# A change to a kernel

A Trainium2 kernel in raw Bass. Each change is traced through the code before it is run; then its result is given, and at the end why.

## The inputs

From the reference program:

~~~python
D_MODEL = 1024
BATCH = 1
SEQ = 512
DEPTH = 1
DEC_BATCH = 8
DEC_SEQ = 8
PAST_LEN = 4096
PAGE_SIZE = 128
POOL_WIDTH = D_MODEL // 2
POOL_WINDOWS = (2, 4, 8, 16)
N_POOL_GROUPS = len(POOL_WINDOWS)
POOL_GROUP = POOL_WIDTH // N_POOL_GROUPS
POOL_HIST = max(POOL_WINDOWS) - 1
N_HEADS = 8
HEAD_DIM = 64
ATTN_WIDTH = N_HEADS * HEAD_DIM
MOBA_BLOCK = 256
MOBA_TOPK = 3
Q_BLOCK = 128
ATTN_SCALE = HEAD_DIM ** -0.5
MIX_IN = POOL_WIDTH + 3 * ATTN_WIDTH
MIX_WIDTH = POOL_WIDTH + ATTN_WIDTH
N_GROUPS = 4
EXPERTS_PER_GROUP = 8
N_EXPERTS = N_GROUPS * EXPERTS_PER_GROUP
EXPERT_TOPK = 2
D_FF_EXPERT = D_MODEL // 2
ROW_BLOCK = 128
EPS = 1e-6
kernel_name = 'hymba_pool_moba_hmoe_step'
_drawn_inputs = setup_inputs
def setup_inputs(seed: int = 0) -> dict:
    key = jax.random.key(seed)
    ks = jax.random.split(key, 32)
    f32 = jnp.float32
    D = D_MODEL
    n_pages = PAST_LEN // PAGE_SIZE
    n_used = DEC_BATCH * n_pages
    n_phys = n_used + max(1, n_used // 4)
    def nrm(k, shape, scale):
        return jax.random.normal(k, shape, f32) * scale
    return {
        'x_prompt': nrm(ks[0], (BATCH, SEQ, D), 1.0),
        'x_sample': nrm(ks[1], (DEC_BATCH, DEC_SEQ, D), 1.0),
        'cache_k': nrm(ks[2], (DEPTH, n_phys, PAGE_SIZE, N_HEADS, HEAD_DIM), 1.0),
        'cache_v': nrm(ks[3], (DEPTH, n_phys, PAGE_SIZE, N_HEADS, HEAD_DIM), 1.0),
        'state_pool': nrm(ks[4], (DEPTH, DEC_BATCH, POOL_HIST, POOL_WIDTH), 1.0),
        'page_table': jax.random.permutation(ks[5], n_phys)[:n_used].reshape(DEC_BATCH, n_pages).astype(jnp.int32),
        'c_prompt': nrm(ks[6], (BATCH, D), 1.0),
        'c_sample': nrm(ks[7], (DEC_BATCH, D), 1.0),
        'w_ada': nrm(ks[8], (DEPTH, D, 6 * D), 0.5 * D ** -0.5),
        'b_ada': nrm(ks[9], (DEPTH, 6 * D), 0.01),
        'g_attn_norm': 1.0 + nrm(ks[10], (DEPTH, D), 0.02),
        'w_in': nrm(ks[11], (DEPTH, D, MIX_IN), D ** -0.5),
        'g_q': 1.0 + nrm(ks[12], (DEPTH, HEAD_DIM), 0.02),
        'g_k': 1.0 + nrm(ks[13], (DEPTH, HEAD_DIM), 0.02),
        'w_pool': nrm(ks[14], (DEPTH, N_POOL_GROUPS, POOL_GROUP, POOL_GROUP), POOL_GROUP ** -0.5),
        'pool_scale': 1.0 + nrm(ks[15], (DEPTH, POOL_WIDTH), 0.02),
        'w_out': nrm(ks[16], (DEPTH, MIX_WIDTH, D), MIX_WIDTH ** -0.5),
        'g_ffn_norm': 1.0 + nrm(ks[17], (DEPTH, D), 0.02),
        'w_group': nrm(ks[18], (DEPTH, D, N_GROUPS), D ** -0.5),
        'b_group': nrm(ks[19], (DEPTH, N_GROUPS), 0.01),
        'w_expert': nrm(ks[20], (DEPTH, D, N_EXPERTS), D ** -0.5),
        'b_expert': nrm(ks[21], (DEPTH, N_EXPERTS), 0.01),
        'w_gate': nrm(ks[22], (DEPTH, N_EXPERTS, D, D_FF_EXPERT), D ** -0.5),
        'w_up': nrm(ks[23], (DEPTH, N_EXPERTS, D, D_FF_EXPERT), D ** -0.5),
        'w_down': nrm(ks[24], (DEPTH, N_EXPERTS, D_FF_EXPERT, D), D_FF_EXPERT ** -0.5),
    }
def setup_inputs(seed=0):
    import zlib
    import numpy as np
    out = dict(_drawn_inputs(seed))
    spreads = {}
    factors = {'cache_v': 3.164,
     'b_ada': 3.716,
     'g_attn_norm': 2.992,
     'g_q': 8.0,
     'g_k': 2.809,
     'pool_scale': 8.0,
     'g_ffn_norm': 5.665,
     'b_group': 8.0,
     'b_expert': 31.433}
    for name, (base, spread) in spreads.items():
        noise = np.random.default_rng([zlib.crc32(name.encode()), seed]).standard_normal(out[name].shape)
        drawn = base * np.exp(spread * noise) if base else spread * noise
        out[name] = jnp.asarray(drawn.astype(out[name].dtype))
    for name, factor in factors.items():
        out[name] = (out[name] * factor).astype(out[name].dtype)
    return out
~~~

## The kernel

This version passes the check below. Parts that the changes do not touch are left out, as marked.

~~~python
import concourse.bass as bass
from concourse import mybir
from contextlib import ExitStack
import numpy as np
D = 1024
NP, NB, NQ = 512, 8, 8
NS = NB * NQ
NT = NP + NS
KT = D // 128
NSEQ = 1 + NB
PW, AW, HD, NH = 512, 512, 64, 8
HIST = 15
PAST, PAGE, BLK, TOPK = 4096, 128, 256, 3
NBLK = PAST // BLK
CH = 512
NCH = PAST // CH
PPC = CH // PAGE
NE, FF = 32, 512
RB = 64
MAXBLK = NE + 2 * NT // RB
NOV = MAXBLK - NE
TT = (NT + 127) // 128
EPS = 1e-6
OFF = -1e30
FLOOR = -3e38
U = 4096
US = HIST + NQ
KVS = 6
UW = HIST + NP + NB * US
def const_layout():
    at, out = 0, {}
    for name, width in (("ident", 128), ("sel", NSEQ), ("heads", 128), ("before", 128), ("causal", NP),
                        ("jbias", BLK), ("blockoff", NBLK), ("newbias", NB // 2 * NS), ("iota", 64),
                        ("share", 4 * 16), ("valid", TT), ("payload", TT * 2), ("thr", 9),
                        ("slopes", NH), ("eps", 1), ("two", NOV // 2), ("ovid", NOV), ("half", 1), ("dump", 1)):
        out[name] = (at, width)
        at += width
    return out, at
def build_kernel(nc, d, o):
    f32, i32, u32 = mybir.dt.float32, mybir.dt.int32, mybir.dt.uint32
    ALU, ACT, AX = mybir.AluOpType, mybir.ActivationFunctionType, mybir.AxisListType
    ds = bass.ds
    ctx = ExitStack()
    with ctx:
        def sb(name, shape, dt=f32):
            return ctx.enter_context(nc.sbuf_tensor(name, shape, dt))
        def sem(name):
            return ctx.enter_context(nc.semaphore(name))
        ring = sb("ring", [128, 6 * U])
        wbuf = sb("wbuf", [128, U])
        xP = wbuf[:, :].rearrange("p (k t) -> p k t", k=KT)
        uxr = sb("uxr", [128, 4 * UW])
# ... lines 53 to 55 left out
        hP, hS = sb("hP", [128, KT, NP]), sb("hS", [128, KT, NS])
# ... lines 57 to 63 left out
        L = big[:, 0:PAST + 128]
        PT = [big[:, PAST + 128 + 512 * i:PAST + 128 + 512 * (i + 1)] for i in range(3)]
# ... lines 66 to 69 left out
        CL, CW = const_layout()
        cst = sb("cst", [128, CW])
        C = {n: cst[:, a:a + w] for n, (a, w) in CL.items()}
# ... lines 73 to 77 left out
        coef = part[:, 256:256 + KT * NSEQ].rearrange("p (k s) -> p k s", s=NSEQ)
# ... lines 79 to 109 left out
        B = [ctx.enter_context(nc.psum_tensor(f"bank{i}", [128, 512], f32)) for i in range(8)]
        h2d = nc.dram_tensor("h2d", (2 * NT, 512), f32, kind="Internal").ap()
        y2 = nc.dram_tensor("y2", (4 * NT, 512), f32, kind="Internal").ap()
# ... lines 113 to 134 left out
        def kv_region(x):
            r_ = x % KVS
            if r_ < 4 or x >= 4 * NCH * 2:
                return ring[:, r_ * 2048:(r_ + 1) * 2048]
            return wbuf[:, (r_ - 4) * 2048:(r_ - 3) * 2048]
        def k_at(x):
            return kv_region(x).rearrange("p (g j s) -> p g j s", g=PPC, j=4)
        def v_at(x):
            return kv_region(x).rearrange("p (g n) -> p g n", g=PPC)
        wo = [ring[:, i * U:(i + 1) * U].rearrange("p (k n) -> p k n", k=4) for i in (4, 3)]
        eslot = [[ring[:, i * U:(i + 1) * U] for i in three] for three in ((1, 2, 0), (5, 3, 4))]
        def chain(eng, sm, start=0):
            n = [0]
            def then(ins):
                n[0] += 1
                ins.then_inc(sm, 1)
                eng.wait_ge(sm, start + n[0])
            return then, n
# ... lines 153 to 161 left out
        def cut(n):
            a = at[0]
            at[0] += n
            assert at[0] <= 2048
            return rs[:, a:a + n]
# ... lines 167 to 201 left out
        def mo(n):
            a = o_[0]
            o_[0] += n
            assert o_[0] <= PAST + 128 + 33 * 64
            return big[:, a:a + n]
        Xg = [mo(512) for _ in range(2)]
        XT = [mo(512) for _ in range(2)]
# ... lines 209 to 217 left out
        NJ = 10
# ... lines 219 to 223 left out
        def sp_pages(ap):
            return nc.values_load_multi_w_load_instructions(
                ap, engines=(mybir.EngineType.SP,), min_val=0, max_val=d["v"].shape[0] - 1,
                skip_runtime_bounds_check_because="a page table names pages of the pool")[1]
# ... lines 228 to 236 left out
        def _(sp):
# ... lines 238 to 241 left out
            sp.dma_start(cst[:, :], d["consts"]).then_inc(s["small"], 16)
            sp.dma_start(wbuf[:, :], d["xP"]).then_inc(s["x_in"], 16)
            sp.dma_start(uxr[:, NT:NT + KT * NS], d["xS"]).then_inc(s["x_in"], 16)
            w_ada, w_in = d["w_ada"], d["w_in"]
# ... lines 246 to 254 left out
            def late_ada(x):
                if x not in late_load:
                    return
                j = late_load.index(x)
                if j in (0, 2):
                    sp.wait_ge(s["zP"], 4 if j == 0 else 8)
                else:
                    sp.wait_ge(s["ada_part"], 4 + late_before[j])
                i = late_slot[j]
                sp.dma_start(ring[:, i * U:(i + 1) * U], w_ada[4 + j]).then_inc(slot_full[i], 16)
            def pair_loads(pr):
                for y in range(4 * NCH):
# ... lines 267 to 271 left out
                    if x == 4:
                        sp.wait_ge(s["h_scaled"], 1 + KT)
                    if x == 64:
                        sp.wait_ge(s["zP"], 12)
# ... lines 276 to 289 left out
                    if x == 68:
                        sp.dma_start(wbuf[:, :], d["xP"]).then_inc(s["xP_back"], 16)
                    if x == 74:
                        sp.wait_ge(s["ypool_out"], 4)
# ... lines 294 to 306 left out
            def load_expert(e, p, blk=None):
                for i, w in enumerate((wg, wu, wd)):
                    if blk is not None:
                        sp.wait_ge(s[("gate_done", "gate_up", "down")[i]], blk + 1)
                    sp.dma_start(eslot[p][i], w[ds(e, 1), :, :].rearrange("a q n -> (a q) n")).then_inc(e_full[p][i], 16)
# ... lines 312 to 346 left out
            for t in range(TT - 1):
                sp.wait_ge(s["final"], NJ + KT * (t + 1))
                sp.dma_start(yT[:, :, 128 * t:128 * t + 128], xP[:, :, 128 * t:128 * t + 128]).then_inc(s["stored"], 16)
            sp.wait_ge(s["final"], NJ + KT * (TT - 1) + 2)
            sp.dma_start(yT[:, :, NP:NT], xS[:, :, :]).then_inc(s["stored"], 16)
# ... lines 352 to 357 left out
        def _(pool):
# ... lines 359 to 363 left out
            pool.wait_ge(s["zeroed"], 3)
            pool.wait_ge(s["h_scaled"], 1 + KT)
            pool.memset(uX[:, :, 0:HIST], 0.0).then_inc(s["zeroed"], 1)
            pool.wait_ge(s["zeroed"], 4)
# ... lines 368 to 393 left out
            for k in range(KT):
                pool.wait_ge(s["h_scaled2"], k + 1)
                pool.tensor_scalar(hP[:, k, :], hP[:, k, :], modT[:, 3 * KT + k, 0:1], None, ALU.add).then_inc(s["h2_ready"], 1)
            pool.wait_ge(s["mixS"], 1)
            pool.tensor_scalar(spread_last[:, 0:64], C["iota"], 2.0, C["half"], ALU.mult, ALU.add).then_inc(s["placed"], 1)
# ... lines 399 to 405 left out
            def gather(p):
                pool.indirect_dma_start(Xg[p], None, h2d, bass.IndirectOffsetOnAxis(gix[p][:, :], 0),
                                        bounds_check=2 * NT - 1, oob_is_err=False).then_inc(gathered[p], 16)
            def stage(dst, column, at):
                pool.sem_inc(s["settle"], 1)
                pool.tensor_copy(dst, column).then_inc(s["list_staged"], 1)
                pool.wait_ge(s["list_staged"], at)
# ... lines 413 to 427 left out
                pool.wait_ge(s["x_turned"], 2 * i + p + 2)
                pool.sem_inc(s["settle"], 1)
                gather(q)
                if last:
                    return
                pool.wait_ge(y_scat[p], 16 * i + 16)
                stage(six[p][:, :], tblS[:, 1, ds(2 * i + p, 1)], 4 * i + (2 * p + 5))
                pool.wait_ge(s["y_out"], 2 * i + p + 3)
                pool.wait_ge(y_scat[1 - p], 16 * i + 16 * (p + 1))
                pool.sem_inc(s["settle"], 1)
                pool.indirect_dma_start(y2, bass.IndirectOffsetOnAxis(six[p][:, :], 0), Yo[p], None,
                                        bounds_check=4 * NT - 1, oob_is_err=False)\
                    .then_inc(y_scat[p], 16)
            pool.wait_ge(s["filled"], 32)
            with pool.Fori(0, n_last) as i:
                for p in range(2):
                    pool_expert(i, p, False)
            pool.tensor_copy(last_two[:, 0:1], tblS[:, 0, ds(2 * n_last + 1, 1)]).then_inc(s["last_spread"], 1)
            pool.tensor_copy(last_two[:, 1:2], wtab[:, ds(2 * n_last + 1, 1)]).then_inc(s["last_spread"], 1)
            pool_expert(n_last, 0, False)
            pool_expert(n_last, 1, True)
        def norm_roots(act, sq_s, sum_s, root_s):
            for k in range(KT):
                act.activation(sq[:, k, 0:NP], xP[:, k, :], ACT.Square)
                act.activation(sq[:, k, NP:NT], xS[:, k, :], ACT.Square).then_inc(sq_s, 1)
            act.wait_ge(sum_s, 2)
            act.activation(rstd[:, 0:NP], B[4][:, :], ACT.Sqrt, scale=1.0 / D, bias=C["eps"])
            act.activation(rstd[:, NP:NT], B[5][:, 0:NS], ACT.Sqrt, scale=1.0 / D, bias=C["eps"]).then_inc(root_s, 1)
        def norm_shift(act, scaled_s, ready_s, shift):
            for k in range(KT):
                act.wait_ge(scaled_s, k + 2)
                act.activation(hP[:, k, :], hP[:, k, :], ACT.Identity, bias=modT[:, shift * KT + k, 0:1])\
                    .then_inc(ready_s, 1)
        def norm_pe(pe, sq_s, sum_s):
            for k in range(KT):
                pe.wait_ge(sq_s, k + 1)
                p_ = pe.matmul(B[4][:, :], ones[:, :], sq[:, k, 0:NP], start=k == 0, stop=k == KT - 1)
                s_ = pe.matmul(B[5][:, 0:NS], ones[:, :], sq[:, k, NP:NT], start=k == 0, stop=k == KT - 1)
            p_.then_inc(sum_s, 1)
            s_.then_inc(sum_s, 1)
        def norm_coef(dve, then, g, scale):
            then(dve.scalar_tensor_tensor(coef, modT[:, scale * KT:(scale + 1) * KT, :], 1.0,
                                          g.unsqueeze(2).to_broadcast([128, KT, NSEQ]), ALU.add, ALU.mult))
        def norm_scale(dve, then, scaled_s, rP, rS, shift):
            h4_ = hS[:, :, :].rearrange("p k (b q) -> p k b q", b=NB)
            then(dve.tensor_tensor(h4_, xS.rearrange("p k (b q) -> p k b q", b=NB),
                                   coef[:, :, 1:NSEQ].unsqueeze(3).to_broadcast([128, KT, NB, NQ]), ALU.mult))
            then(dve.tensor_tensor(hS[:, :, :], hS[:, :, :], rS.unsqueeze(1).to_broadcast([128, KT, NS]), ALU.mult))
            dve.tensor_tensor(h4_, h4_, modT[:, shift * KT:(shift + 1) * KT, 1:NSEQ].unsqueeze(3)
                              .to_broadcast([128, KT, NB, NQ]), ALU.add).then_inc(scaled_s, 1)
            for k in range(KT):
                dve.scalar_tensor_tensor(hP[:, k, :], xP[:, k, :], coef[:, k, 0:1], rP,
                                         ALU.mult, ALU.mult).then_inc(scaled_s, 1)
        pieces = [(qS[:, :, :].rearrange("p j t -> p (j t)"), 0), (kS[:, :, :].rearrange("p j t -> p (j t)"), 1)]
        pieces += [(qP[:, m, :], 0) for m in range(4)] + [(kP[:, m, :], 1) for m in range(4)]
        hsq = [vP[:, 0, 0:256], vP[:, 1, 0:256]] + [vP[:, m, :] for m in range(4)]
        hsq += [ring[:, 4 * U + 512 * m:4 * U + 512 * (m + 1)] for m in range(4)]
        hrt = [vP[:, 2, 0:256], vP[:, 3, 0:256]] + hsq[2:]
        square_at = {28: (2, 3), 32: (4, 5), 46: (6, 7), 48: (8, 9)}
        sum_at = {30: (2, 3), 34: (4, 5), 50: (6, 7), 52: (8, 9)}
        root_at = {31: (2, 3), 35: (4, 5), 51: (6, 7), 53: (8, 9)}
        norm_at = {38: 2, 39: 3, 40: 4, 41: 5, 55: 6, 56: 7, 57: 8, 58: 9}
        hbank = [B[3], B[2], B[5], B[3], B[7], B[3], B[5], B[7], B[5], B[3]]
        pool_at = {16: 0, 18: 1, 20: 2, 24: 3}
        pairs = [(j, i) for j in range(4) for i in range(4)]
        zbank = [B[6], B[5], B[6], B[5]]
        z_at = {1: (0, 2), 3: (0, 3), 6: (1, 0), 11: (1, 1), 15: (1, 2), 17: (1, 3), 26: (2, 0), 35: (2, 1),
                37: (2, 2), 39: (2, 3), 47: (3, 0), 55: (3, 1), 58: (3, 2), 59: (3, 3)}
        ypool_at = {63: 0, 64: 1, 65: 2, 66: 3}
        step_at = {g: x for x, g in enumerate((68, 69, 70, 71, 72, 73, 74, 75, 76, 77, 78, 80, 81, 82, 83, 84, 86, 87, 88, 89, 90,
                                               91, 92, 93, 95, 96, 97, 99, 100, 101, 102, 103, 104, 105, 106))}
        lower_at = {73: (0,), 75: (1,), 77: (2,), 79: (3, 4), 96: (5,), 99: (6,), 103: (7,)}
        mix_at = {107: (0,), 109: (1,), 110: (2,), 111: (3, 4), 113: (5,), 116: (6,), 119: (7,)}
        square2_at = {108: 0, 110: 1, 111: 2, 112: 3, 113: 4, 114: 5, 117: 6, 120: 7}
        sum2_at = {110: 0, 112: 1, 113: 2, 114: 3, 115: 4, 116: 5, 118: 6, 120: 7}
        def scored_by(g):
            return 2 * sum(1 for h, x in step_at.items() if h <= g and x % 2 == 0 and x < 32)
        def valued_by(g):
            return sum(1 for h, x in step_at.items() if h <= g and x % 2 == 0 and x >= 4)
        def lowered_by(g):
            return sum(len(ms) for h, ms in lower_at.items() if h <= g)
        def head_sums_by(g):
            return 2 + 2 * sum(1 for h in sum_at if h <= g)
        @block.scalar
        def _(act):
            act.wait_ge(s["small"], 64)
            act.wait_ge(s["zeroed"], 3)
            act.activation(scT[:, 0:KT * NSEQ], cT, ACT.Silu).then_inc(s["silu"], 1)
            act.wait_ge(s["x_in"], 32)
            norm_roots(act, s["squared"], s["sums"], s["rooted"])
            for u in range(4):
                act.wait_ge(s["ada_part"], u + 1)
                act.activation((part[:, :], part2)[u % 2], B[u % 2][:, :], ACT.Copy).then_inc(s["ada_copied"], 1)
            norm_shift(act, s["h_scaled"], s["h_ready"], 0)
            act.wait_ge(s["zP"], 1)
            act.activation(uX[:, 0, HIST:HIST + NP], B[7][:, :], ACT.Copy).then_inc(s["zP_out"], 1)
            def head_square(i):
                x = pieces[i][0]
                act.activation(hsq[i][:, 0:x.shape[1]], x, ACT.Square).then_inc(s["hsq"], 1)
            def head_root(i):
                w = pieces[i][0].shape[1]
                act.wait_ge(s["hsum"], i + 1)
                act.activation(hrt[i][:, 0:w], hbank[i][:, 0:w], ACT.Sqrt, scale=1.0 / HD, bias=C["eps"])\
                    .then_inc(s["hroot"], 1)
            act.wait_ge(s["zS_out"], 1)
            head_square(0)
            head_root(0)
            act.wait_ge(s["zS_out"], 4)
            head_square(1)
            act.wait_ge(s["placed"], 4)
            act.wait_ge(s["zP"], 2)
            act.activation(uX[:, 1, HIST:HIST + NP], B[4][:, :], ACT.Copy).then_inc(s["zP_out"], 1)
            def act_pair(pr, point):
                act.wait_ge(s["o_sum"], pr + 1)
                for c in range(NCH):
                    point(32 * pr + 2 * c)
                    act.wait_ge(s["s_out"], NCH * pr + c + 3)
                    if c >= 4:
                        act.wait_ge(s["g_summed"], NCH * pr + c - 1)
                    for n in range(2):
                        ins = act.activation(unused[2 * (c % 4) + n], B[c % 2][:, BLK * n:BLK * (n + 1)], ACT.Copy,
                                             accum_out=gsum[:, 2 * c + n:2 * c + n + 1])
                    ins.then_inc(s["g_summed"], 1)
                    point(32 * pr + 2 * c + 1)
                act.wait_ge(s["exp_bias"], pr + 1)
                def turned_out(g):
                    act.wait_ge(s["turned"], 8 * pr + g + 2)
                    if g >= 3:
                        act.wait_ge(s["kv_used"], KVS + 32 * pr + 16 + 2 * (g - 3) + 2)
                    act.activation(PT[g % 3], B[g % 2][:, :], ACT.Copy).then_inc(s["turned_out"], 1)
                    if g:
                        for n in range(2):
                            point(32 * pr + 16 + 2 * (g - 1) + n)
# ... lines 561 to 622 left out
            def turned_out_p(f):
                e, h = divmod(f, 2)
                i = pairs[e][1]
                act.wait_ge(s["p_turned"], f + 1)
                if e >= 2:
                    act.wait_ge(s["p_valued"], e - 1)
                act.activation(pPT[e % 2][h][:, 0:i + 1, :], B[7][:, 0:128 * (i + 1)].rearrange("p (t q) -> p t q", q=128),
                               ACT.Copy).then_inc(s["p_turned_out"], 1)
            def prompt_out(g):
# ... lines 632 to 650 left out
                if g in square2_at:
                    m = square2_at[g]
                    act.wait_ge(s["res1"], KT + m + 1)
                    if m >= 2:
                        act.wait_ge(s["sq_summed"], m - 1)
                    act.activation(sqt[m % 2], xP[:, m, :], ACT.Square).then_inc(s["squared2"], 1)
                if g == 122:
                    act.wait_ge(s["sums2"], 1)
                    act.activation(rms2[:, :], B[2][:, 0:4], ACT.Sqrt, scale=1.0 / D, bias=C["eps"]).then_inc(s["rooted2"], 1)
            def beside(g):
                projected_out(g)
                prompt_out(g)
# ... lines 663 to 676 left out
            def tok_out(t):
                r = min(128, NT - 128 * (t // 2))
                act.wait_ge(s["h2_turn"], t + 1)
                act.activation(h2tok[0:r, t // 2, 512 * (t % 2):512 * (t % 2) + 512], B[t % 2][0:r, :], ACT.Copy)\
                    .then_inc(s["h2_out"], 1)
            def tok_store(t):
                r = min(128, NT - 128 * t)
                act.wait_ge(s["h2_out"], 2 * t + 2)
                act.dma_start(h2d[256 * t:256 * t + 2 * r, :].rearrange("(p h) n -> p (h n)", h=2),
                              h2tok[0:r, t, :]).then_inc(s["h2_stored"], 16)
# ... lines 687 to 718 left out
        def _(dve):
# ... lines 720 to 723 left out
            def ada_add(u, bank):
                dve.wait_ge(s["ada_cols"], u + 1)
                dve.tensor_tensor(modT[:, 4 * u:4 * u + 4, :], bank[:, 0:4 * NSEQ].rearrange("p (c s) -> p c s", s=NSEQ),
                                  bcol[:, 4 * u:4 * u + 4].unsqueeze(2).to_broadcast([128, 4, NSEQ]), ALU.add)\
                    .then_inc(s["ada_done"], 1)
# ... lines 729 to 731 left out
            norm_coef(dve, then, g1, 1)
            norm_scale(dve, then, s["h_scaled"], rstd[:, 0:NP], rstd[:, NP:NT], 0)
            dve.wait_ge(s["h_scaled"], 1 + KT)
            then(dve.tensor_scalar(gq, gq, HD ** -0.5, None, ALU.mult))
            then(dve.memset(qst, 0.0))
            then(dve.memset(L[:, PAST:PAST + 128], 0.0))
            def z_copied(n_):
                dve.wait_ge(s["zS"], n_ + 1)
                dve.tensor_copy(zst[n_], B[5 + n_][:, :]).then_inc(s["zS_copied"], 1)
            def z_turned(n_):
                dve.wait_ge(s["zS_turned"], n_ + 1)
                return B[n_][:, :].rearrange("p (c h t) -> p c h t", c=4, h=2)
# ... lines 744 to 747 left out
            def head_norm(i):
                x, which = pieces[i]
                r = hrt[i][:, 0:x.shape[1]]
                dve.wait_ge(s["hroot"], i + 1)
                then(dve.reciprocal(r, r))
                dve.scalar_tensor_tensor(x, x, (gq, gk)[which], r, ALU.mult, ALU.mult).then_inc(s["normed"], 1)
# ... lines 754 to 756 left out
            PER = 10
# ... lines 758 to 767 left out
                def new_keys():
                    dve.wait_ge(s["new_scored"], pr + 1)
                    dve.wait_ge(s["newT"], pr + 1)
                    dve.tensor_tensor_reduce(L[:, PAST:PAST + NS], B[3][:, 0:NS], nb[:, ds(pr, 1), :].rearrange("p a t -> p (a t)"),
                                             1.0, FLOOR, ALU.add, ALU.max, nmax).then_inc(s["new_out"], 1)
# ... lines 773 to 833 left out
            def beside(x):
                if x in cols_at:
                    ada_add(4 + cols_at[x], B[7])
                if x in pool_at:
                    pooling(pool_at[x])
                if x in norm_at:
                    head_norm(norm_at[x])
            def prompt_softmax(g):
                if step_at.get(g, 32) < 32:
# ... lines 843 to 848 left out
                    for h in range(2):
                        lgt, z = plog[e % 2][h][:, 0:w], 6 * (e % 2) + h
                        if x % 2 == 0:
# ... lines 852 to 854 left out
                            dve.scalar_tensor_tensor(lgt, C["causal"][:, NP - w:NP], C["slopes"][:, 2 * j + h:2 * j + h + 1],
                                                     B[5 + h][:, 0:w], ALU.mult, ALU.add).then_inc(s["p_logits"], 1)
                            dve.wait_ge(s["p_logits"], 2 * e + h + 1)
                            dve.tensor_reduce(pst[:, z:z + 1], lgt, AX.X, ALU.max, negate=True).then_inc(s["p_neg"], 1)
                        else:
                            dve.wait_ge(s["p_exp"], 2 * e + h + 1)
# ... lines 861 to 886 left out
                if g == 122:
                    dve.wait_ge(s["rooted2"], 1)
                    then(dve.reciprocal(rms2[:, :], rms2[:, :]))
                    dve.tensor_tensor(spread.rearrange("p (t n) -> p t n", t=4), C["ident"].unsqueeze(1).to_broadcast([128, 4, 128]),
                                      rms2[:, :].unsqueeze(2).to_broadcast([128, 4, 128]), ALU.mult).then_inc(s["rms_spread"], 1)
                if g in (124, 125):
# ... lines 893 to 895 left out
                    for k in range(4 * (g - 124), 4 * (g - 123)):
                        dve.scalar_tensor_tensor(hP[:, k, :], xP[:, k, :], coef[:, k, 0:1], B[5][:, :],
                                                 ALU.mult, ALU.mult).then_inc(s["h_scaled2"], 1)
            def both(g):
                beside(g)
                prompt_softmax(g)
            for pr in range(4):
                dve_pair(pr, both)
            then(dve.tensor_tensor(halves, C["ident"][:, 0:36], C["ident"][:, 64:100], ALU.add))
            dve.wait_ge(s["mixS_turned"], 1)
            zt = B[3][:, :].rearrange("p (c h b q) -> p c h b q", c=4, h=2, b=NB)
# ... lines 907 to 914 left out
            then(dve.tensor_tensor(h4_, xS.rearrange("p k (b q) -> p k b q", b=NB),
                                   coef[:, :, 1:NSEQ].unsqueeze(3).to_broadcast([128, KT, NB, NQ]), ALU.mult))
            dve.wait_ge(s["sqS_done"], 1)
            dve.tensor_reduce(sumS, sqS.rearrange("p k t -> p t k"), AX.X, ALU.add).then_inc(s["sumS_ready"], 1)
# ... lines 919 to 970 left out
            NTH = 9
# ... lines 972 to 1015 left out
            named = B[5][:, 0:MAXBLK]
            free, scat, back = (hP[:, 2, MAXBLK * i:MAXBLK * (i + 1)] for i in range(3))
            dve.tensor_scalar(back, named, 2.0 * NT + 1, -2.0 * NT, ALU.is_gt, ALU.mult)
            then(dve.tensor_scalar(free, named, 1.0, C["dump"], ALU.is_lt, ALU.mult))
# ... lines 1020 to 1038 left out
            def dve_expert(i, p):
                dve.wait_ge(s["silu_ready"], 2 * i + p + 1)
                dve.tensor_tensor(aa[p], gs[p], B[2][:, 0:256], ALU.mult).then_inc(s["act_ready"], 1)
                dve.wait_ge(s["down"], 2 * i + p + 1)
                dve.wait_ge(y_scat[p], 16 * i + 16)
                dve.tensor_copy(Yo[p], B[4 + p][:, :]).then_inc(s["y_out"], 1)
# ... lines 1045 to 1053 left out
            def combine(t):
                r = min(128, NT - 128 * t)
                dve.wait_ge(y_back[t], 32)
                dve.wait_ge(s["weighted"], t + 1)
                dve.scalar_tensor_tensor(yc[t % 2][0:r, :], yb[t][1][0:r, :], wts[0:r, 1, t:t + 1], yc[t % 2][0:r, :],
                                         ALU.mult, ALU.add).then_inc(s["combined"], 1)
            def join_sample(f, bank, need):
                add = part[:, 0:4 * NS].rearrange("p (k b q) -> p k b q", k=4, b=NB)
                if need is not None:
                    dve.wait_ge(s["final"], need)
                then(dve.tensor_tensor(
                    add, bank.rearrange("p k (b q) -> p k b q", b=NB),
                    modT[:, 5 * KT + 4 * f:5 * KT + 4 * f + 4, 1:NSEQ].unsqueeze(3).to_broadcast([128, 4, NB, NQ]), ALU.mult))
                dve.tensor_tensor(xS[:, 4 * f:4 * f + 4, :], xS[:, 4 * f:4 * f + 4, :],
                                  part[:, 0:4 * NS].rearrange("p (k t) -> p k t", k=4), ALU.add).then_inc(s["final"], 1)
            dve.wait_ge(s["ada_done"], 14)
            for c in range(4):
                for h in range(2):
                    k = 4 * h + c
                    dve.wait_ge(s["c_turned"], 2 * c + h + 1)
                    dve.scalar_tensor_tensor(xP[:, k, :], join_bank[c][h][:, :], modT[:, 5 * KT + k, 0:1], xP[:, k, :],
                                             ALU.mult, ALU.add).then_inc(s["final"], 1)
            for f in range(2):
# ... lines 1077 to 1080 left out
            for t in range(TT):
                if t < TT - 1:
                    combine(t + 1)
                for f in range(2):
                    dve.wait_ge(s["c_turned"], NJ + 2 * t + f + 1)
                    bank = B[2 * (t % 2) + f]
                    if t < TT - 1:
                        for k in range(4 * f, 4 * f + 4):
                            x = xP[:, k, 128 * t:128 * t + 128]
                            dve.scalar_tensor_tensor(x, bank[:, (k % 4) * 128:(k % 4) * 128 + 128], modT[:, 5 * KT + k, 0:1], x,
                                                     ALU.mult, ALU.add).then_inc(s["final"], 1)
# ... lines 1092 to 1095 left out
        def _(pe):
# ... lines 1097 to 1099 left out
            pe.sem_inc(s["turned"], 1)
            pe.sem_inc(s["turned_out"], 1)
            pe.sem_inc(s["newT"], 1)
            pe.sem_inc(s["o_sum"], 1)
            pe.sem_inc(s["o_scaled"], 1)
            pe.sem_inc(s["oT_out"], 1)
            pe.sem_inc(s["y_out"], 2)
            pe.wait_ge(s["zeroed"], 3)
            pe.wait_ge(s["silu"], 1)
            norm_pe(pe, s["squared"], s["sums"])
            def ada_part(bank, w):
                for k in range(KT):
                    j = k % 4
                    last = pe.matmul(bank[32 * j:32 * j + 32, :], scT[:, NSEQ * k:NSEQ * k + 32], w[:, k, :], start=k < 4, stop=k >= 4)
                last.then_inc(s["ada_part"], 1)
            def columns(u):
                pe.wait_ge(s["ada_copied"], u + 1)
                pe.wait_ge(s["ada_done"], u + 1)
                for c in range(4):
                    last = pe.matmul(B[2 + u % 2][:, NSEQ * c:NSEQ * (c + 1)], (part[:, :], part2)[u % 2][:, 128 * c:128 * c + 128],
                                     C["sel"], start=True, stop=True)
                last.then_inc(s["ada_cols"], 1)
            for u in range(4):
                pe.wait_ge(slot_full[u], 16)
                ada_part(B[u % 2], slot[u])
                if u:
                    columns(u - 1)
            columns(3)
            def pool_tile(m, bank, k):
                return pe.matmul(bank[:, :], slot[4][:, k, 128 * m:128 * m + 128], hP[:, k, :], start=k == 0, stop=k == KT - 1)
            pe.wait_ge(s["h_scaled"], 1)
            pe.wait_ge(slot_full[4], 16)
            for k in range(KT):
                pe.wait_ge(s["h_ready"], k + 1)
                last = pool_tile(0, B[7], k)
            last.then_inc(s["zP"], 1)
            def sample_z(n, ks):
                for k in ks:
                    for h, i in enumerate(((0, 1), (3, 2))[n]):
                        last = pe.matmul(B[5 + n][64 * h:64 * h + 64, :], hS[:, k, :], slot[win_slot[i]][:, k, :],
                                         start=k == 0, stop=k == KT - 1)
                return last
            def turn_z(n):
                pe.wait_ge(s["zS_copied"], n + 1)
                for c in range(4):
                    last = pe.transpose(B[n][:, 128 * c:128 * c + 128], zst[n][:, 128 * c:128 * c + 128], C["ident"])
                last.then_inc(s["zS_turned"], 1)
            pe.wait_ge(slot_full[5], 16)
            sample_z(0, range(KT)).then_inc(s["zS"], 1)
            pe.wait_ge(slot_full[2], 32)
            pe.wait_ge(slot_full[3], 32)
            sample_z(1, range(3))
            turn_z(0)
            sample_z(1, range(3, 7))
            def head_sum(i):
                w = pieces[i][0].shape[1]
                pe.wait_ge(s["hsq"], i + 1)
                if i in (5, 8, 9):
                    pe.wait_ge(s["hroot"], 8 if i > 5 else 4)
                if i in (4, 7):
                    pe.wait_ge(s["ada_done"], 2 + 4 + (4 if i == 4 else 6))
                pe.matmul(hbank[i][:, 0:w], C["heads"], hsq[i][:, 0:w], start=True, stop=True).then_inc(s["hsum"], 1)
            head_sum(0)
            sample_z(1, (7,)).then_inc(s["zS"], 1)
            for k in range(4):
                pool_tile(1, B[4], k)
            turn_z(1)
            for k in range(4, KT):
                last = pool_tile(1, B[4], k)
            last.then_inc(s["zP"], 1)
            def pe_pair(pr, point):
                pe.wait_ge(s["q_staged"], pr + 1)
                if pr:
                    pe.wait_ge(s["hroot"], head_sums_by(32 * pr - 1))
                if valued_by(32 * pr - 1):
                    pe.wait_ge(s["p_stored"], valued_by(32 * pr - 1))
                def new_scores():
                    for j in range(4):
                        for i in range(2):
                            last = pe.matmul(B[3][32 * j:32 * j + 32, 0:NS], qst[:, i, j, :], kS[:, j, :], start=i == 0, stop=i == 1)
                    last.then_inc(s["new_scored"], 1)
# ... lines 1181 to 1198 left out
                def values(p, i, rhs, first, final):
                    for j in range(4):
                        last = pe.matmul(B[4][32 * j:32 * j + 32, 128 * i:128 * i + 128], p[:, 32 * j:32 * j + 32],
                                         rhs[:, 128 * j:128 * j + 128], start=first, stop=final)
                    return last
                def chunk_values(g):
                    if g == 0:
                        pe.wait_ge(s["o_scaled"], pr + 1)
                        pe.matmul(B[4][:, 0:256], C["ident"], L[:, PAST + 64:PAST + 128].unsqueeze(1).to_broadcast([128, 4, 64]),
                                  start=True, stop=False)
                    pe.wait_ge(s["turned_out"], 8 * pr + g + 2)
                    for i in range(2):
# ... lines 1211 to 1216 left out
                for g in range(8):
# ... lines 1218 to 1220 left out
                    for t in range(4):
                        a = (4 * g + t) * 128
                        last = pe.transpose(B[g % 2][:, 128 * t:128 * t + 128], L[:, a:a + 128], C["ident"])
                    last.then_inc(s["turned"], 1)
                    if g:
# ... lines 1226 to 1228 left out
                if pr == 3:
                    pe.wait_ge(s["rooted2"], 1)
                pe.transpose(B[2][:, 128:256], L[:, PAST:PAST + 128], C["ident"]).then_inc(s["newT"], 1)
                chunk_values(7)
                pe.wait_ge(s["newT_out"], pr + 1)
# ... lines 1234 to 1236 left out
                pe.wait_ge(s["o_scaled"], pr + 2)
                pe.transpose(B[2][:, 256:384], On[:, 0:128], C["ident"])
                pe.transpose(B[2][:, 368:496], On[:, 128:256], C["ident"]).then_inc(s["oT"], 1)
            pe.wait_ge(s["h_ready"], KT)
            def project(x):
                if x == 0:
                    head_sum(1)
                if x in cols_at:
                    j = cols_at[x]
                    pe.wait_ge(s["ada_copied"], 4 + 2 * j + 2)
                    for i in range(4):
                        last = pe.matmul(B[7][:, NSEQ * i:NSEQ * (i + 1)], late_parts[i // 2][:, 128 * (i % 2):128 * (i % 2) + 128],
                                         C["sel"], start=True, stop=True)
                    last.then_inc(s["ada_cols"], 1)
                if x in late_at:
# ... lines 1252 to 1266 left out
                if x in ypool_at:
# ... lines 1268 to 1276 left out
                    if g % 2:
                        pe.wait_ge(s["new_out"], x // 32 + 1)
                    pe.matmul(B[5 + g % 2][:, :], wpool[:, g, :], uX[:, g, HIST:HIST + NP], start=True, stop=True)
                    pe.matmul(B[7 - 4 * (g % 2)][:, 0:NS], wpool[:, g, :], uxs[:, g, :, HIST:US], start=True, stop=True)\
                        .then_inc(s["ypool"], 1)
                if x in z_at:
# ... lines 1283 to 1290 left out
                    for k in range(KT):
                        if i < 3:
                            last = pe.matmul(zbank[m][:, :], zw[:, k, 128 * m:128 * m + 128], hP[:, k, :],
                                             start=k == 0, stop=k == KT - 1)
                        else:
                            last = pe.matmul(zbank[m][:, :], hP[:, k, 128 * m:128 * m + 128], zw[:, k, :],
                                             start=k == 0, stop=k == KT - 1)
                    last.then_inc(s["zP"], 1)
            def turn_p(f):
                e, h = divmod(f, 2)
                i = pairs[e][1]
                pe.wait_ge(s["p_prob"], f + 1)
                if f:
                    pe.wait_ge(s["p_turned_out"], f)
                for t in range(i + 1):
                    last = pe.transpose(B[7][:, 128 * t:128 * t + 128], plog[e % 2][h][:, 128 * t:128 * t + 128], C["ident"])
                last.then_inc(s["p_turned"], 1)
            def prompt_part(g):
                if g in step_at:
# ... lines 1310 to 1325 left out
                    if x % 2 == 0 and x // 2 < 16:
# ... lines 1327 to 1336 left out
                        for h in range(2):
                            pe.matmul(B[5 + h][:, 0:128 * (i + 1)], qP[64 * h:64 * h + 64, j, 128 * i:128 * i + 128],
                                      kP[64 * h:64 * h + 64, j, 0:128 * (i + 1)], start=True, stop=True).then_inc(s["p_scores"], 1)
                for m in lower_at.get(g, ()):
                    if m == 0:
# ... lines 1342 to 1357 left out
                if g == 121:
                    pe.wait_ge(s["sq_summed"], KT)
                    pe.wait_ge(s["oT_out"], 7)
                    for t in range(4):
                        last = pe.matmul(B[2][:, t:t + 1], sqa[:, 128 * t:128 * t + 128], ones[:, 0:1], start=True, stop=True)
                    last.then_inc(s["sums2"], 1)
                if g == 123:
# ... lines 1365 to 1369 left out
                    pe.wait_ge(s["res1"], 2 * KT)
                    pe.matmul(B[5][:, :], ones[:, :], spread, start=True, stop=True).then_inc(s["rms_out"], 1)
            def pe_beside(g):
                project(g)
                prompt_part(g)
# ... lines 1375 to 1382 left out
            def route_part(k):
                pe.wait_ge(s["h2_ready"], k + 1)
                return pe.matmul(B[6][64 * (k % 2):64 * (k % 2) + 64, :], wrt[:, k, :], hP[:, k, :], start=k < 2, stop=k >= KT - 2)
            for k in range(2):
                route_part(k)
            pe.wait_ge(s["mixS_copied"], 1)
            for c in range(4):
                last = pe.transpose(B[3][:, 128 * c:128 * c + 128], zoS[:, 128 * c:128 * c + 128], C["ident"])
            last.then_inc(s["mixS_turned"], 1)
            for k in range(2, KT):
                last = route_part(k)
            last.then_inc(s["route_parts"], 1)
            pe.wait_ge(s["sumS_ready"], 1)
            pe.matmul(B[2][:, NS:2 * NS], ones[:, :], sumS, start=True, stop=True).then_inc(s["sumS_out"], 1)
            pe.wait_ge(s["route_copied"], 1)
            for t in range(4):
                last = pe.matmul(B[4][:, 36 * t:36 * t + 36], zr[:, 128 * t:128 * t + 128], halves, start=True, stop=True)
            last.then_inc(s["route_scores"], 1)
            pe.wait_ge(s["h2S_ready"], 1)
# ... lines 1402 to 1405 left out
            pe.wait_ge(s["routeS_copied"], 1)
            pe.matmul(B[4][0:NS, 144:180], zr[:, NP:NT], halves, start=True, stop=True).then_inc(s["route_scoresS"], 1)
            def tok(k, t):
                return hP[:, k, 128 * t:128 * t + 128] if t < 4 else hS[:, k, :]
            def turn_tok(t):
                r = min(128, NT - 128 * (t // 2))
                if t >= 2:
                    pe.wait_ge(s["h2_out"], t - 1)
                for k in range(4):
                    last = pe.transpose(B[t % 2][0:r, 128 * k:128 * k + 128], tok(4 * (t % 2) + k, t // 2), C["ident"])
                last.then_inc(s["h2_turn"], 1)
# ... lines 1417 to 1420 left out
            pe.matmul(B[7][:, 0:32 * TT], C["before"], hotm.rearrange("p t e -> p (t e)"), start=False, stop=True)
            pe.matmul(B[7][:, 32 * TT:32 * TT + 32], ones[:, :], cnt[:, TT, :], start=True, stop=True).then_inc(s["ranked"], 1)
            def last_columns(j, bank, halves_):
                pe.wait_ge(s["ada_copied"], 4 + 2 * j + 2)
                for i in range(4):
                    last = pe.matmul(bank[:, NSEQ * i:NSEQ * (i + 1)], halves_[i // 2][:, 128 * (i % 2):128 * (i % 2) + 128],
                                     C["sel"], start=True, stop=True)
                last.then_inc(s["ada_cols"], 1)
# ... lines 1429 to 1433 left out
            def list_sum(bank, c):
                for x in range(2 * TT):
                    for h in range(2):
                        last = pe.matmul(bank[64 * h:64 * h + 64, 0:MAXBLK], rows[:, x, :], blks[:, x, c, :],
                                         start=x == 0, stop=x == 2 * TT - 1)
                return last
# ... lines 1440 to 1446 left out
            def turn_rows(p):
                for c in range(4):
                    last = pe.transpose(B[0][:, 128 * c:128 * c + 128], Xg[p][:, 128 * c:128 * c + 128], C["ident"])
                last.then_inc(s["x_turned"], 1)
# ... lines 1451 to 1491 left out
            for c in range(4):
                if c == 3:
                    pe.wait_ge(s["final"], 2)
                for h in range(2):
                    pe.matmul(join_bank[c][h][:, :], Yo[1][64 * h:64 * h + 64, 128 * c:128 * c + 128],
                              spread_last[64 * h:64 * h + 64, 0:NP], start=True, stop=True).then_inc(s["c_turned"], 1)
            pe.wait_ge(s["final"], 4)
            for c in range(4):
# ... lines 1500 to 1516 left out
def constants():
    lay, width = const_layout()
    c = np.zeros((128, width), np.float32)
    def put(name, a):
        at, w = lay[name]
        c[:a.shape[0], at:at + w] = a.reshape(a.shape[0], -1)
# ... lines 1523 to 1538 left out
    put("iota", np.tile(np.arange(64), (128, 1)))
    t = np.arange(16)
    put("share", np.tile(np.concatenate([1.0 / np.minimum(t + 1, 2 << g) for g in range(4)]), (128, 1)))
# ... lines 1542 to 1544 left out
    put("thr", np.tile(RB * (np.arange(9) + 1), (128, 1)))
    put("slopes", np.tile(2.0 ** -(np.arange(NH) + 1.0), (128, 1)))
    put("eps", np.full((128, 1), EPS))
    put("two", np.tile(2 * np.arange(NOV // 2), (128, 1)))
    put("half", p[:, None] // RB - 2)
    put("dump", np.full((128, 1), 8 * NT))
    put("ovid", np.tile(np.arange(NOV), (128, 1)))
    return c
def kernel(**inputs):
# ... lines 1554 to 1564 left out
    def tiles(w):
        e, r, n = w.shape
        return cc(w.reshape(e, r // 128, 128, n).transpose(0, 2, 1, 3)).reshape(e, 128, r // 128 * n)
    def units(w):
        return tiles(cc(w.reshape(w.shape[0], -1, 512).transpose(1, 0, 2)))
# ... lines 1570 to 1583 left out
    d = {n: nc.dram_tensor(f"in_{n}", v.shape, _mybir.dt.from_np(v.dtype), kind="ExternalInput").ap() for n, v in arr.items()}
    o = {n: nc.dram_tensor(f"out_{n}", sh, _mybir.dt.float32, kind="ExternalOutput").ap() for n, sh in outs.items()}
# ... lines 1586 to 1594 left out
~~~

## The check

Each version is built for the chip and then run in the instruction-level simulator with its race detector on. The run must end, and the outputs must be finite and agree with the reference within bounds. A version can fail by a data race, a semaphore race, a deadlock, NaN or inf, wrong values, a read of memory that it has not written, or a refusal by the build. The simulator fills memory that was never written with NaN and refuses most reads of bytes that still belong to an earlier tile. The race detector takes semaphore waits and drains, with what follows from them, as order. Queue order serves between TensorE's matmuls and transposes, except in the row-tile case below; on another engine it does not order a compute instruction's write after an earlier compute instruction's read, whatever the distance. It also counts as data races, when nothing orders them, two engines on one PSUM bank and 32-partition quadrant, reads included; two matmuls from different row tiles of one tiling mode into one bank and quadrant; and two Pool instructions in which different Q7 cores both read or both write the same 16 partitions, the cores being counted from each operand's start partition. A wait on an engine's compute instruction covers its earlier compute instructions. Most reads of SBUF or PSUM bytes last written under another tensor's name are refused, padding included.

## Change 1, to the kernel above

~~~diff
--- before.py
+++ after.py
@@ -455,7 +455,7 @@
             act.activation(rstd[:, NP:NT], B[5][:, 0:NS], ACT.Sqrt, scale=1.0 / D, bias=C["eps"]).then_inc(root_s, 1)
         def norm_shift(act, scaled_s, ready_s, shift):
             for k in range(KT):
-                act.wait_ge(scaled_s, k + 2)
+                act.wait_ge(scaled_s, k + 1)
                 act.activation(hP[:, k, :], hP[:, k, :], ACT.Identity, bias=modT[:, shift * KT + k, 0:1])\
                     .then_inc(ready_s, 1)
         def norm_pe(pe, sq_s, sum_s):
@@ -470,14 +470,14 @@
                                           g.unsqueeze(2).to_broadcast([128, KT, NSEQ]), ALU.add, ALU.mult))
         def norm_scale(dve, then, scaled_s, rP, rS, shift):
             h4_ = hS[:, :, :].rearrange("p k (b q) -> p k b q", b=NB)
+            for k in range(KT):
+                dve.scalar_tensor_tensor(hP[:, k, :], xP[:, k, :], coef[:, k, 0:1], rP,
+                                         ALU.mult, ALU.mult).then_inc(scaled_s, 1)
             then(dve.tensor_tensor(h4_, xS.rearrange("p k (b q) -> p k b q", b=NB),
                                    coef[:, :, 1:NSEQ].unsqueeze(3).to_broadcast([128, KT, NB, NQ]), ALU.mult))
             then(dve.tensor_tensor(hS[:, :, :], hS[:, :, :], rS.unsqueeze(1).to_broadcast([128, KT, NS]), ALU.mult))
             dve.tensor_tensor(h4_, h4_, modT[:, shift * KT:(shift + 1) * KT, 1:NSEQ].unsqueeze(3)
                               .to_broadcast([128, KT, NB, NQ]), ALU.add).then_inc(scaled_s, 1)
-            for k in range(KT):
-                dve.scalar_tensor_tensor(hP[:, k, :], xP[:, k, :], coef[:, k, 0:1], rP,
-                                         ALU.mult, ALU.mult).then_inc(scaled_s, 1)
         pieces = [(qS[:, :, :].rearrange("p j t -> p (j t)"), 0), (kS[:, :, :].rearrange("p j t -> p (j t)"), 1)]
         pieces += [(qP[:, m, :], 0) for m in range(4)] + [(kP[:, m, :], 1) for m in range(4)]
         hsq = [vP[:, 0, 0:256], vP[:, 1, 0:256]] + [vP[:, m, :] for m in range(4)]
@@ -1127,7 +1127,8 @@
             columns(3)
             def pool_tile(m, bank, k):
                 return pe.matmul(bank[:, :], slot[4][:, k, 128 * m:128 * m + 128], hP[:, k, :], start=k == 0, stop=k == KT - 1)
-            pe.wait_ge(s["h_scaled"], 1)
+            for _ in range(5):
+                pe.matmul(B[6][:, :], C["ident"], C["causal"], start=True, stop=True)
             pe.wait_ge(slot_full[4], 16)
             for k in range(KT):
                 pe.wait_ge(s["h_ready"], k + 1)
@@ -1145,6 +1146,7 @@
                     last = pe.transpose(B[n][:, 128 * c:128 * c + 128], zst[n][:, 128 * c:128 * c + 128], C["ident"])
                 last.then_inc(s["zS_turned"], 1)
             pe.wait_ge(slot_full[5], 16)
+            pe.wait_ge(s["h_scaled"], 1 + KT)
             sample_z(0, range(KT)).then_inc(s["zS"], 1)
             pe.wait_ge(slot_full[2], 32)
             pe.wait_ge(slot_full[3], 32)
~~~

### Trace

1. Hunks in order.
   - `norm_shift`: the ACT wait on `h_scaled` drops from `k + 2` to `k + 1`.
   - `norm_scale`: the eight `hP` products move ahead of the three `hS` operations. `h_scaled` still totals 9, with `hS` now ninth. Touched: `hP`, `hS`, `xP`, `xS`, `coef`, `rstd`, `modT`.
   - PE, before `pool_tile`: `wait_ge(h_scaled, 1)` goes, and five matmuls of `C["ident"]` by `C["causal"]` into `B[6]` come in.
   - PE, before `sample_z(0, ...)`: `wait_ge(h_scaled, 1 + KT)` comes in.

2. Do the ACT counts fit the new order? At k=0, DVE's first product raises `h_scaled` to 1 and ACT waits for 1. At k=4 it is 5 against 5, and at k=7 it is 8 against 8. Each in-place shift of `hP[:, k, :]` therefore follows its product. ACT also reads `modT` at `shift`. The `coef` operation goes through `then`, and a wait on a DVE instruction covers the earlier ones, so `modT` additions issued before it are covered. The hunk's own pairing holds.

3. Is `hS` complete when PE reads it? `sample_z(0)` now stands behind `h_scaled >= 9`, and the ninth increment is on the last `hS` addition. The first two `hS` operations use `then`, so each in-place step waits for its predecessor. `sample_z(1)` follows on the same queue. Closed by the added wait.

4. The five matmuls: K=128, M=128, N=512 in fp32 fill exactly one 2 KiB bank. PE has waited on `silu`, which ACT raises after `small >= 64`, and both constants come from the `cst` load; `put` starts from `np.zeros`, so all rows are written. `B[6]` is next written by `sample_z(1)` with `start=True` at k=0 over both 64-partition halves and all 512 columns, so no dummy value survives. The contraction starts at row 0 in both cases, so no second row tile arises. DVE reads `B[6]` in `z_copied(1)` only after `zS >= 2`. No earlier printed user of `B[6]` exists. Legal and ordered.

5. `sample_z(0)` writes `B[5]`, which ACT read in the second Sqrt. The nine-count comes from DVE products using `rstd`, downstream of the roots; the exact wait falls in left-out lines 720 to 723. The old one-count rested on the same DVE order.

6. Who else drew order from the old final value? SP at `x == 4`, Pool before `pool.memset(uX[:, :, 0:HIST], 0.0)` and DVE itself all wait for `1 + KT`, which now as before means all eleven operations are done.

7. ACT is different. After `norm_shift` it runs `act.wait_ge(s["zP"], 1)`, then `act.activation(uX[:, 0, HIST:HIST + NP], B[7][:, :], ACT.Copy)`. Formerly its last shift waited for 9. Now the chain is: DVE product 8, `h_scaled` 8, ACT shift 7, `h_ready` 8, PE `pool_tile(0, B[7], 7)`, `zP` 1, ACT write. PE's new wait for 9 comes after that `zP` increment, so it adds nothing. The ACT write is unordered with the three `hS` operations.

8. Does the write meet bytes those operations read? They read `xS`, `coef`, `rS = rstd[:, NP:NT]` and `modT`. SP loads `xS` into `uxr[:, NT:NT + KT * NS]`, columns 576 to 1087, leaving 0 to 575 free, exactly the `NT` width of `rstd`. The name `uxr` and its width `4 * UW` (2844) match `uX` and its sample part sharing that buffer, and Pool's `h_scaled >= 1 + KT` before clearing `uX` fits such sharing. The declarations of `rstd`, `xS` and `uX` are left out, so this is inferred from printed widths and waits.

9. With that layout, `uX[:, 0, 15:527]` covers columns 15 to 526, whether groups are 527 or 711 wide. `rS` is columns 512 to 575, so 512 to 526 overlap. DVE's second `hS` operation reads `rS` while ACT may write those columns. The eight `hP` products that read `rP` are covered by `h_scaled >= 8`; the `rS` read is not.

10. Can anything else supply the order? `slot_full[4]` precedes `zP`, and its load lies in left-out lines; as printed, PE waits only for the first 16, with no visible tie to the ninth count. Between `norm_shift` and the copy, ACT has only the `zP` wait.

11. Forecast: a data race between ACT's first `uX` copy and DVE's read of the sample part of `rstd`, flagged whatever the timing. The other places close. The residual doubt is the unseen layout of `uxr`.

Verdict before the run: it fails with a data race (chance of passing: 14 in 100).

### Result

The version failed with a data race.

~~~text
RaceCondition: Single-core race (core 0)
WRITE(uxr) without proper synchronization with prior op READ(uxr) which is DVE instruction #16, but this WRITE is only synchronized with DVE instructions through #14.
Prior Instruction I-5190 : DVE TensorTensor wait:S[dve]>=3 out=[dt.float32@hS_set:[[512, 128], [1, 512]]] in=[dt.float32@hS_set:[[512, 128], [1, 512]], dt.float32@uxr_set+512:[[2844, 128], [0, 8], [1, 64]]] op=AluOpType.mult  update:S[dve]++1
Current Instruction I-4435 : ACT Activation wait:S[zP]>=1 out=[dt.float32@uxr_set+15:[[2844, 128], [1, 512]]] in=[dt.float32@bank7_set:[[512, 128], [1, 512]], 0, 1, 0] func=ActivationFunctionType.Copy  update:S[zP_out]++1
~~~

## Trying a fix

Step 9 found it. READ #16 is the second hS product, reading rS at uxr+512 over 64 columns; the ACT write covers uxr+15 for 512. Through zP, ACT knows only DVE #14, the eighth hP product. The copy needs ACT's own wait for the ninth h_scaled increment.

~~~diff
--- before.py
+++ after.py
@@ -521,4 +521,5 @@
             norm_shift(act, s["h_scaled"], s["h_ready"], 0)
             act.wait_ge(s["zP"], 1)
+            act.wait_ge(s["h_scaled"], 1 + KT)
             act.activation(uX[:, 0, HIST:HIST + NP], B[7][:, :], ACT.Copy).then_inc(s["zP_out"], 1)
             def head_square(i):
~~~

The ninth increment sits on the last hS addition, so the wait orders all three hS operations before this and every later ACT instruction. Those DVE operations need nothing from the copy or from zP, so no cycle arises, and h_scaled still ends at 9. The early hP shifts keep their counts. The remaining risk is a second race in the left-out lines that the first report hid. Chance of passing: 91 in 100.

The patched version passed the check.

The run confirms that ACT's own wait for the ninth increment removes the race and the check found no second fault behind it; the patched version was not run on a chip. The patch cures the fault and keeps the reordering. It gives up only the overlap of the first `uX` copy with the three `hS` operations. The five matmuls into `B[6]` passed along with the rest and were not tested alone.

## Why change 1 failed

The deciding rule, that the engines synchronise only through semaphores, comes from the Trainium skill's architecture page, which calls unsynchronised access to one memory a real hazard. In the kernel before the change the `hS` operations came first, and ACT's wait for `k + 2`, 9 at k = 7, covered them. A chip could let ACT overwrite part of `rS` before DVE reads it; no chip was run.

The trace in hindsight. Steps 7 to 9 decided it, and they hold. The recount gives 15 shared columns, 512 to 526.

Steps 8 and 9 rested on an inferred layout, since the declarations of `rstd` and `uX` are left out. The message settles it with its start columns and its row width of 2844. Step 10's doubt about `slot_full[4]` is settled too, as the message finds no order past DVE #14. Step 5 left its wait unseen; the patched version passed, so the check reports nothing there.

To carry over. When operations are moved behind a counted increment that another engine used as its release, follow that engine, and any engine that took its order through it, past the edited wait until another wait covers the moved operations. On the way, check whether any write meets bytes that the moved operations read or write, whether any read meets bytes that they write, and, in PSUM, whether another engine's access, reads included, meets their bank and 32-partition quadrant.
